# A change to a kernel

A Trainium2 kernel in Tile for eight cores. Each change is traced through the code before it is run; then its result is given, and at the end why.

## The inputs

From the reference program:

~~~python
D_MODEL = 1024
BATCH = 1
SEQ = 512
DEPTH = 1
N_META = 16
FOURIER_GROUPS = 4
FOURIER_GROUP_DIM = 128
FOURIER_WIDTH = FOURIER_GROUPS * FOURIER_GROUP_DIM
CONV_HEADS = 8
CONV_HEAD_DIM = 64
CONV_WIDTH = CONV_HEADS * CONV_HEAD_DIM
CONV_TAPS = 3
N_BRANCHES = 2
D_FF = 2816
RMS_EPS = 1e-6
IN_COLS = FOURIER_WIDTH + 3 * CONV_WIDTH + N_BRANCHES * D_MODEL
DILATED_PATTERNS = ((128, 1), (512, 4), (2048, 16))
N_GROUPS = len(DILATED_PATTERNS)
HEADS_PER_GROUP = 4
N_HEADS_A = N_GROUPS * HEADS_PER_GROUP
HEAD_DIM = 128
QKV_WIDTH = N_HEADS_A * HEAD_DIM
ATTN_OUT = HEADS_PER_GROUP * HEAD_DIM
CONV_DIM = D_MODEL
CONV_WIDTH_2 = 31
FFN_CONV_WIDTH = 3
N_BUCKETS = 32
MAX_DISTANCE = 2048
IN_WIDTH = 3 * QKV_WIDTH + 2 * CONV_DIM + 2 * D_MODEL
LN_EPS = 1e-5
NEG_INF = -1e30
_drawn_inputs = setup_float32
def setup_float32(seed=0):
    out = dict(first_inputs(seed))
    for name, value in second_inputs(seed + 1).items():
        if name != "x":
            out[name + "_2"] = value
    return out
def setup_float32(seed=0):
    import zlib
    import numpy as np
    out = dict(_drawn_inputs(seed))
    spreads = {}
    factors = {'b_gates': 8.0,
     'conv_b_mix': 7.19,
     'g_mix_post': 3.018,
     'g_ffn_pre': 2.872,
     'conv_b_ffn': 5.981,
     'g_ffn_post': 14.79,
     'b_gate_2': 38.48,
     'conv_ln_b_2': 55.926,
     'ffn_conv_b_2': 23.197,
     'rel_bias_2': 3.258,
     'conv_dw_b_2': 31.187,
     'conv_ln_g_2': 23.206,
     'norm_mix_pre_2': 4.672,
     'norm_mix_post_2': 17.342,
     'norm_ffn_pre_2': 4.257,
     'norm_ffn_post_2': 19.8}
    for name, (base, spread) in spreads.items():
        noise = np.random.default_rng([zlib.crc32(name.encode()), seed]).standard_normal(out[name].shape)
        drawn = base * np.exp(spread * noise) if base else spread * noise
        out[name] = __import__('jax').numpy.asarray(drawn.astype(out[name].dtype))
    for name, factor in factors.items():
        out[name] = (out[name] * factor).astype(out[name].dtype)
    return out
def setup_inputs():
    return {k: jnp.asarray(v).astype(jnp.bfloat16) for k, v in setup_float32(0).items()}
~~~

## The kernel

This version passes the check below. Parts that the changes do not touch are left out, as marked.

~~~python
import numpy as np
import ml_dtypes
import concourse.bass as bass
from concourse import mybir
from concourse.libnrt import ArmIdentity
from concourse.replica_groups import get_dma_mask_from_physical, get_hbm_peer
BF = mybir.dt.bfloat16
F32 = mybir.dt.float32
HF = mybir.dt.float16
I32 = mybir.dt.int32
ALU = mybir.AluOpType
ACTF = mybir.ActivationFunctionType
AX = mybir.AxisListType
ET = mybir.EngineType
D = 1024
L1 = 528
NEG = -1e30
GROUP = [list(range(8))]
def input_shard_spec():
    return {
        "w_down": (None, ("core_a", "core_b", "hbm"), None),
        "w_down_2": (None, ("core_a", "core_b", "hbm"), None),
    }
def _bf(a):
    return np.ascontiguousarray(np.asarray(a, np.float32)).astype(ml_dtypes.bfloat16)
def _dft_tables():
    c = np.arange(128)
    ang = 2 * np.pi * ((c[:, None] * c[None, :]) % 128) / 128
    feat = np.concatenate([np.cos(ang), np.sin(ang)], 1) / np.sqrt(128.0)
    t = np.arange(L1)
    seq = np.zeros((2, L1, 2, 264))
    for hf in range(2):
        tp = (15 + 64 * np.arange(8)[:, None] + 33 * hf + np.arange(33)[None, :]).reshape(-1)
        a = 2 * np.pi * ((t[:, None] * tp[None, :]) % L1) / L1
        seq[hf, :, 0] = np.cos(a) / np.sqrt(L1)
        seq[hf, :, 1] = -np.sin(a) / np.sqrt(L1)
    return feat.astype(np.float16), seq.reshape(2 * L1, 528).astype(np.float16)
def _bucket(dist):
    d = np.maximum(dist, 1).astype(np.float32)
    large = 16 + (np.log(d / np.float32(16)) / np.float32(np.log(2048 / 16)) * np.float32(16)).astype(np.int32)
    large = np.minimum(large, 31)
    return np.where(dist < 16, dist, large)
def _bias_tables():
    dist = 543 - np.arange(800)
    valid = dist >= 0
    b = _bucket(np.maximum(dist, 0))
    onehot = np.zeros((32, 800))
    onehot[b[valid], np.arange(800)[valid]] = 1.0
    mask = np.full((3, 800), NEG)
    mask[0][valid & (dist <= 128)] = 0.0
    mask[1][valid & (dist % 4 == 0)] = 0.0
    mask[2][valid & (dist % 16 == 0)] = 0.0
    return _bf(onehot), _bf(mask)
def kernel(tc, ins, outs):
    nc = tc.nc
    out = outs[0]
    pid = nc.partition_id()
    hf = pid % 2
    g4 = pid // 2
    feat_np, seq_np = _dft_tables()
    onehot_np, mask_np = _bias_tables()
# ... lines 62 to 66 left out
    bvec_d = nc.dram_tensor("bvec_scratch", [3, 768], BF)
    sb = tc.sbuf_pool(name="sb", bufs=1)
    psp = tc.psum_pool(name="ps", bufs=8)
    with sb as P, psp as PS, tc.manual_schedule(engines={ET.Activation, ET.Pool, ET.SP}):
        def T(shape, dt, name, tag=None):
            return P.tile(shape, dt, name=name, tag=tag or name)
        def bank(dt=F32):
            return PS.tile([128, 512 if dt == F32 else 1024], dt, name="bank", tag="bank")
        mm = nc.tensor.matmul
        V = nc.vector
        A = nc.scalar
        G = nc.gpsimd
        def bc(ap, shape):
            return ap.to_broadcast(shape)
        NP, ND = 11, 14
        def after(dma, gate):
            tc.add_manual_dep(
                dma.ins, gate.ins.name,
                mybir.DependencyInfo(mybir.DependencyClass.Sync, mybir.DependencyReason.DATA),
                reason="keep prefetch behind the exchange",
            )
        tick = T([128, 8], F32, "tick")
        nticks = [0]
        def mark():
            i = nticks[0]
            nticks[0] += 1
            return G.memset(tick[:, i:i + 1], 0.0)
        def win(base, steps):
            return bass.AP(base.tensor, base.offset, [list(base.ap[0])] + [list(q) for q in steps])
        def r8(name):
            return ins[name][0].rearrange("(k p) -> k p", p=128)
        LNEXP = "natural_log_exp_and_others"
        A.preload_act_table_set(LNEXP)
# ... lines 100 to 113 left out
        identf = T([128, 128], F32, "identf")
        def warm(src, n, cols):
            ps = bank()
            for _ in range(n):
                mm(ps[:, :cols], onesh[:], src, start=True, stop=True)
        xt = T([128, 5, D], BF, "xt", "xt")
        x2 = ins["x"][0]
        vg = T([8, 128], BF, "vg")
        nc.scalar.dma_start(out=idf[:], in_=ident_d[:, :])
        nc.sync.dma_start(out=xt[:, 0, :], in_=x2[0:128, :])
        nc.scalar.dma_start(out=xt[0:16, 4, :], in_=ins["meta_tokens"][:, :])
        for i in range(1, 4):
            nc.sync.dma_start(out=xt[:, i, :], in_=x2[128 * i:128 * i + 128, :])
        G.dma_start(out=vg[:], in_=r8("g_mix_pre"))
        warm(win(onesh[:], [(0, 4), (1, 128)]), 8, 512)
        def wcols(t, src, off, n):
            return nc.sync.dma_start(
                out=t, in_=src[:, bass.ds(off, n)].rearrange("(k p) n -> p k n", p=128)
            )
        w1 = ins["w_in"][0]
        w1s = {}
        w1t = T([128, 8, 768], BF, "w1t", "w1t")
# ... lines 136 to 141 left out
        v0 = T([6, 128], BF, "v0")
        G.dma_start(out=v0[0:2, :], in_=ins["b_gates"][0, bass.ds(pid * 256, 256)].rearrange("(a p) -> a p", p=128))
        G.dma_start(out=v0[2:5, :], in_=ins["conv_w_mix"][0][:, bass.ds(g4 * 128, 128)])
        G.dma_start(out=v0[5:6, :], in_=ins["conv_b_mix"][:, bass.ds(g4 * 128, 128)])
        G.dma_start(out=feat[:], in_=feat_d[:, :])
        wcols(w1s["v"], w1, g4 * 128 + 1536, 128)
        wcols(w1s["b"], w1, g4 * 128 + 1024, 128)
        nc.sync.dma_start(
            out=seq[:, 0:4], in_=seq_d[bass.ds(hf * L1, 512), :].rearrange("(i p) (a t) -> p i a t", p=128, a=2)
        )
        nc.sync.dma_start(
            out=seq[0:16, 4], in_=seq_d[bass.ds(hf * L1 + 512, 16), :].rearrange("p (a t) -> p a t", a=2)
        )
        wcols(w1t[:, :, 512:768], w1, pid * 256 + 2048, 256)
        def wfull(src, kt, name, tag, parts=2):
            t = T([128, kt, D], BF, name, tag)
            w = D // parts
            for q in range(parts):
                d = nc.sync.dma_start(out=t[:, :, w * q:w * q + w], in_=src[:, w * q:w * q + w].rearrange("(k p) n -> p k n", p=128))
                if q == 0:
                    first = d
            return t, first
        def wup_load(src, name):
            t = T([128, 8, 2, 352], BF, name, "wup")
            first = None
            for a in range(2):
                d = nc.sync.dma_start(
                    out=t[:, :, a, :],
                    in_=src[:, bass.ds(pid * 352 + 2816 * a, 352)].rearrange("(k p) n -> p k n", p=128),
                )
                first = first or d
            return t, first
        def wdown_load(src, name):
            t = T([128, 3, D], BF, name, "wdown")
            d = nc.sync.dma_start(out=t[:, 0:2, :], in_=src[0:256, :].rearrange("(k p) n -> p k n", p=128))
            nc.sync.dma_start(out=t[0:96, 2, :], in_=src[256:352, :])
            return t, d
        wc, _ = wfull(ins["w_conv_out"][0], 4, "wc", "w4b")
        xo = T([66, D], BF, "xo")
        V.memset(xo[64:66, :], 0.0)
        nc.sync.dma_start(out=xo[0:1, :], in_=ins["meta_tokens"][15:16, :])
        nc.sync.dma_start(out=xo[1:65, :], in_=x2[bass.ds(pid * 64, 64), :])
        wf, _ = wfull(ins["w_fourier"][0], 4, "wf", "w4a")
        relb = T([32, 12], BF, "relb")
        nc.sync.dma_start(out=relb[:], in_=ins["rel_bias_2"][:, :])
        onehot = T([32, 768], BF, "onehot")
        nc.sync.dma_start(out=onehot[:], in_=onehot_d[:, bass.ds(32 - hf * 32, 768)])
        bmask = T([3, 768], BF, "bmask", "qT")
        nc.sync.dma_start(out=bmask[:], in_=bmask_d[:, bass.ds(32 - hf * 32, 768)])
        gnames = ["g_mix_post", "g_ffn_pre", "g_ffn_post", "norm_mix_pre_2", "norm_mix_post_2", "norm_ffn_pre_2",
                  "norm_ffn_post_2", "conv_ln_g_2", "conv_ln_b_2"]
        v1a = T([24, 128], BF, "v1a")
        v1b = T([82, 128], BF, "v1b")
        for i in range(3):
            G.dma_start(out=v1a[8 * i:8 * i + 8, :], in_=r8(gnames[i]))
        def convvec(wn, bn, name, eng):
            v = T([8, 352], BF, name)
            w = ins[wn][0][:, bass.ds(pid * 352, 3168)]
            for a in range(2):
                eng.dma_start(out=v[3 * a:3 * a + 3, :], in_=w[:, 2816 * a:2816 * a + 352])
            b = ins[bn][0, bass.ds(pid * 352, 3168)]
            eng.dma_start(out=v[6:8, :], in_=bass.AP(b.tensor, b.offset, [[2816, 2], [1, 352]]))
            return v
        v2a = convvec("conv_w_ffn", "conv_b_ffn", "v2a", G)
        wo1 = T([128, 8, D], BF, "wo1", "w8")
        def wo1_piece(q):
            sl = slice(256 * q, 256 * q + 256)
            return nc.sync.dma_start(out=wo1[:, :, sl], in_=ins["w_out"][0][:, sl].rearrange("(k p) n -> p k n", p=128))
        wo1_piece(0)
        wo1_piece(1)
        for i in range(3, 9):
            nc.sync.dma_start(out=v1b[8 * i - 24:8 * i - 16, :], in_=r8(gnames[i]))
        nc.sync.dma_start(out=v1b[48:79, :], in_=ins["conv_dw_w_2"][0][:, bass.ds(pid * 128, 128)])
        nc.sync.dma_start(out=v1b[79:80, :], in_=ins["conv_dw_b_2"][:, bass.ds(pid * 128, 128)])
        nc.sync.dma_start(out=v1b[80:82, :], in_=ins["b_gate_2"][0, bass.ds(pid * 256, 256)].rearrange("(a p) -> a p", p=128))
        class Exchange:
            def __init__(self, dsts, mode):
                self.dsts, self.n = dsts, 0
                self.mode = [mode] * len(dsts) if isinstance(mode, str) else mode
                self.incs = {}
            def __enter__(self):
                self.cm = tc.collective(replica_groups=GROUP, shared_outs=list(self.dsts), sems=len(self.dsts))
                self.cc = self.cm.__enter__()
                return self
            def __exit__(self, *e):
                return self.cm.__exit__(*e)
            def send(self, i, src):
                kw = {"rearrange": "R p S f -> S p R f"} if self.mode[i] == "a2a" else {"repeat": "R p f -> S p R f"}
                self.incs[i] = self.cc.remote_dma_broadcast_einops(self.dsts[i], src, remote_sem=self.cc.sems[i], **kw)
            def send_pair(self, i, src, slot):
                for arm in tc.SwitchCoreId([ET.Pool], n=128):
                    peer = get_hbm_peer(arm.pa)
                    dst = slot(arm.logical % 2)
                    own = get_dma_mask_from_physical(arm.pa.phys, arm.pa.phys)
                    for to, rid, mask in ((peer.peer_pid, peer.peer_routing_id, peer.peer_dma_mask), (arm.pa.pnc, arm.pa.rid, own)):
                        self.cc.remote_dma(dst, src, remote_sem=self.cc.sems[i], pid=to, routing_id=rid, dma_engine_mask=mask)
                    self.incs[i] = peer.peer_dma_mask.bit_count() + own.bit_count()
            def send_root(self, parts):
                place = {a.logical: a.pa for a in (ArmIdentity(k, n=128) for k in range(128))}
                for arm in tc.SwitchCoreId([ET.Pool], n=128):
                    rank = arm.logical % 8
                    base = arm.logical - rank
                    route = [get_dma_mask_from_physical(place[base + r].phys, place[base].phys) for r in range(8)]
                    to = place[base]
                    for i, src, slot in parts:
                        self.cc.remote_dma(slot(rank), src, remote_sem=self.cc.sems[i], pid=to.pnc, routing_id=to.rid,
                                           dma_engine_mask=route[rank])
                    if rank == 0:
                        for i, _, _ in parts:
                            self.cc.wait_inc(self.cc.sems[i], sum(m.bit_count() for m in route), acquire=[self.dsts[i]])
            def wait(self, i):
                self.cc.wait_inc(self.cc.sems[i], self.incs[i], acquire=[self.dsts[i]])
        def transpose_vec(src, rows, cols, name):
            ps = bank(BF)
            nc.tensor.transpose(ps[:cols, :rows], src, ident[:rows, :rows])
            t = T([128, rows], F32, name)
            V.tensor_copy(t[:cols, :], ps[:cols, :rows])
            return t
# ... lines 260 to 267 left out
        def squares(tiles):
            for i in tiles:
                n = 128 if i < 4 else 16
                A.activation(junk[:n, :], xt[:n, i, :], ACTF.Square, accum_out=ss[:n, i:i + 1])
# ... lines 272 to 280 left out
        for dt in range(8):
            if dt in (2, 5, 7):
                A.activation(hT[:, dt, 0:528], pst8[dt][:, 0:528], ACTF.Copy, scale=cg0[:, dt:dt + 1])
            else:
                V.tensor_scalar(hT[:, dt, 0:528], pst8[dt][:, 0:528], cg0[:, dt:dt + 1], None, ALU.mult)
        for k in range(8):
            V.tensor_copy(hTw[:, k], win(hT[:, k, bass.ds(hf * 33 + 14, 483)], [(64, 8), (1, 35)]))
        squares((3,))
        lns = T([128, 5], F32, "lns")
# ... lines 290 to 292 left out
        for i in range(5):
            n = 128 if i < 4 else 16
            V.tensor_scalar(dg[:n, i, :n], ident[:n, :n], rst0[:n, i:i + 1], None, ALU.mult)
        uT = T([128, L1], HF, "uT", "ubuf0")
        psu = []
# ... lines 298 to 302 left out
        def cvb(nm, a, n):
            ps = bank()
            w = n * 8
            for k in range(8):
                mm(ps[:, :w], w1s[nm][:, k, :], hTw[:, k, :, a:a + n], start=k == 0, stop=k == 7)
            return ps[:, :w].rearrange("p (s f) -> p s f", s=8)
# ... lines 309 to 321 left out
        rsw = T([128, 8, 35], F32, "rsw", "tD")
        V.tensor_copy(rsw[:], win(rsb[:, bass.ds(hf * 33 + 14, 483)], [(64, 8), (1, 35)]))
        rsw2 = T([128, 8, 35], F32, "rsw2", "tA")
        G.tensor_tensor(rsw2[:], rsw[:], rsw[:], ALU.mult)
# ... lines 326 to 352 left out
        def gv(name):
            i = gnames.index(name)
            return c1a[:, 8 * i:8 * i + 8] if i < 3 else c1b[0][:, 8 * i - 24:8 * i - 16]
        e1 = T([128, 8, 165], HF, "e1")
        e1f = T([128, 8, 33], HF, "e1f")
        with Exchange([e1[:], e1f[:]], "a2a") as ex:
# ... lines 359 to 364 left out
                    gt = T([128, 4, 66], F32, "gt%d%d" % (gi, h), ("tB", "resB")[h])
                    V.tensor_tensor(gt[:], ps[:, :264].rearrange("p (s f) -> p s f", s=4),
                                    win(rsb[:, 15 + 256 * h:15 + 256 * h + 258], [(64, 4), (1, 66)]), ALU.mult)
                    A.activation(s1[:, 4 * h:4 * h + 4, 33 + 66 * gi:99 + 66 * gi], gt[:], ACTF.Sigmoid, bias=c0[:, gi:gi + 1])
            A.preload_act_table_set(LNEXP)
            ex.send(0, s1[:])
            res = T([128, 8, 66], F32, "res", "resA")
            for q in range(2):
                ps = bank(BF)
                for d4 in range(4):
                    dt = 4 * q + d4
                    nc.tensor.transpose(ps[:, 66 * d4:66 * d4 + 66], xo[:, 128 * dt:128 * dt + 128], ident[:66, :66])
                V.tensor_copy(res[:, 4 * q:4 * q + 4, :], ps[:, :264].rearrange("p (a b) -> p a b", a=4))
            psy = bank()
            for i in range(5):
                n = 128 if i < 4 else 16
                for a in range(2):
                    mm(psy[:, :264], pq[:n, i, 128 * a:128 * a + 128], seq[:n, i, a, :], start=(i == 0 and a == 0), stop=(i == 4 and a == 1))
            V.tensor_copy(s1f[:], psy[:, :264].rearrange("p (s f) -> p s f", s=8))
            ex.send(1, s1f[:])
            mk = mark()
            ex.wait(0)
            ex.wait(1)
        for q in (2, 3):
            dma = wo1_piece(q)
            if q == 2:
                after(dma, mk)
        wup1, _ = wup_load(ins["w_up"][0], "wup1")
        v2b = convvec("ffn_conv_w_2", "ffn_conv_b_2", "v2b", nc.sync)
        def stat(sq, n, eps, name, dt=HF):
            ps = bank()
            for k in range(8):
                mm(ps[:, :n], onesh[:], sq[:, k, :], start=k == 0, stop=k == 7)
            st = T([128, n], F32, name + "s", "std%d" % n)
            A.activation(st[:], ps[:, :n], ACTF.Ln, bias=eps[:], scale=1.0 / D)
            rs = T([128, n], dt, name + "r", "rstd%d%s" % (n, "" if dt == HF else "f"))
            A.activation(rs[:], st[:], ACTF.Exp, scale=-0.5)
            return rs
        def half_copy(r, n, name):
            t = T([128, 8, n], HF, name, "r16")
            A.activation(t[:], r, ACTF.Copy)
            return t
        def blocks(n):
            return ((0, 17), (17, 16), (33, 17), (50, 16)) if n == 66 else ((0, 16), (16, 16), (32, 16), (48, 16))
        def eblock(e, n, b):
            o, w = blocks(n)[b]
            return e[:, 64 * o:64 * (o + w)].rearrange("p (r k f) -> p r k f", r=8, k=8)
        def norm_boundary(groups, n, gpost, gpre, res_in, res16, ex, dst, name):
            with tc.manual_schedule(engines={ET.DVE}):
                sq = T([128, 8, n], BF, name + "sq", "sq")
                t1 = T([128, 8, n], HF, name + "t1", "tC")
                for d0, dn, y in groups:
                    sl = slice(d0, d0 + dn)
                    A.activation(sq[:, sl, :], y, ACTF.Square)
                    V.tensor_tensor(t1[:, sl, :], y, bc(gpost[:, sl].unsqueeze(2), [128, dn, n]), ALU.mult)
                rs = stat(sq, n, eps6, name)
                warm(sq[:].rearrange("p a b -> p (a b)")[:, :512], 4, 512)
                sq2 = T([128, 8, n], BF, name + "sq2", "sq2")
                r16 = T([128, 8, n], HF, name + "r16", "t2h")
                hg = T([128, 8, n], HF, name + "hg", "tD")
                hs = (slice(0, 4), slice(4, 8))
                for sl in hs:
                    V.tensor_tensor(t1[:, sl], t1[:, sl], bc(rs[:].unsqueeze(1), [128, 4, n]), ALU.mult)
                for sl in hs:
                    V.tensor_tensor(r16[:, sl], t1[:, sl], res16[:, sl], ALU.add)
                    if sl.start == 0:
                        A.activation(sq2[:, sl], r16[:, sl], ACTF.Square)
                    else:
                        V.tensor_tensor(sq2[:, sl], r16[:, sl], r16[:, sl], ALU.mult)
                    G.tensor_tensor(hg[:, sl], r16[:, sl], bc(gpre[:, sl].unsqueeze(2), [128, 4, n]), ALU.mult)
                rs2 = stat(sq2, n, eps6, name + "b")
                warm(sq2[:].rearrange("p a b -> p (a b)")[:, :512], 4, 512)
                for b, (o, w) in enumerate(blocks(n)):
                    d = dst[:, 8 * o:8 * (o + w)]
                    V.tensor_tensor(d.rearrange("p (k f) -> p k f", k=8), hg[:, :, o:o + w], bc(rs2[:, o:o + w].unsqueeze(1), [128, 8, w]), ALU.mult)
                    ex.send(b, d)
                    warm(d, 5, 8 * w)
                new = T([128, 8, n], F32, name + "res", {"n1": "resB", "n3": "resA", "n5": "resB"}[name])
                V.tensor_tensor(new[:], t1[:], res_in, ALU.add)
                return new
        def tok_mm(w, kts, rhs, n, split=False, grouped=False, at=None):
            banks = [bank(), bank()]
            if split:
                for ps in banks:
                    mm(ps[:, :4 * n], zeros[:], onesh[:, 0:1].to_broadcast([128, 4 * n]), start=True, stop=False)
            for ks in (range(0, 4), range(4, 8)) if split else (range(kts),):
                for dt in range(8):
                    if at and at[0] == dt:
                        at[1]()
                    c = n * (dt % 4)
                    for k in ks:
                        mm(banks[dt // 4][:, c:c + n], w[:, k, 128 * dt:128 * dt + 128], rhs(k), start=not split and k == 0,
                           stop=k == kts - 1 and (not split or dt % 4 == 3))
            halves = [ps[:, :4 * n].rearrange("p (a b) -> p a b", a=4) for ps in banks]
            return halves if not grouped else [(0, 4, halves[0]), (4, 4, halves[1])]
        def gather_pieces(t):
            n = t.shape[-1] // 64
            return [t[:, 64 * o:64 * (o + w)].rearrange("p (r f) -> p r f", r=8) for o, w in blocks(n)]
        res16 = half_copy(res[:], 66, "res16")
        yb = tok_mm(wc, 4, lambda k: e1[:, 2 * k:2 * k + 2, 0:33], 66)
        ya = tok_mm(wf, 4, lambda k: e1f[:, 2 * k:2 * k + 2, :], 66)
        mg1 = T([128, 8, 66], HF, "mg1", "mg")
        ma = T([128, 8, 66], HF, "ma1", "tA")
        mb = T([128, 8, 66], HF, "mb1", "tB")
        def gview(e, lo, n, branch, h):
            return e[:, 4 * branch + 2 * h:4 * branch + 2 * h + 2, lo:lo + 2 * n].rearrange("p r (a f) -> p r a f", a=2)
        def pairs(ap):
            return ap.rearrange("p (r a) f -> p r a f", a=2)
# ... lines 473 to 475 left out
        for h in range(2):
            sl = slice(4 * h, 4 * h + 4)
            V.tensor_tensor(pairs(ma[:, sl, :]), gview(e1, 33, 66, 0, h), pairs(ya[h]), ALU.mult)
            V.tensor_tensor(mg1[:, sl, :], ma[:, sl, :], mb[:, sl, :], ALU.add)
        mx = tok_mm(wo1, 8, lambda k: mg1[:, k, :], 66, grouped=True)
        h2 = T([128, 8 * 66], HF, "h2", "hs")
        e2 = T([128, 64 * 66], HF, "e2", "big_e")
        with Exchange(gather_pieces(e2), "ag") as ex:
            r1 = norm_boundary(mx, 66, gv("g_mix_post"), gv("g_ffn_pre"), res[:], res16, ex, h2, "n1")
            mk = mark()
            A.preload_act_table_set("gelu_apprx_tanh_and_others")
            for b in range(4):
                ex.wait(b)
        msz = (128, 128, 96)
        def ffn_vecs(v, name):
            c = T([128, 3, 8], F32, name)
            for i, n in enumerate(msz):
                ps = bank(BF)
                nc.tensor.transpose(ps[:n, :8], v[:, 128 * i:128 * i + n], ident[:8, :8])
                V.tensor_copy(c[:n, i, :], ps[:n, :8])
            dgf = T([96, 6, 96], HF, name + "dg")
            for j in range(6):
                V.tensor_scalar(dgf[:, j, :], ident[:96, :96], c[:96, 2, j:j + 1], None, ALU.mult)
            return c, dgf
        tapw = lambda k: c1b[0][:, 48 + k:49 + k]
        diag = T([128, NP, 128], BF, "diag", "w1t")
        bv = T([3, 768], BF, "bv")
        vecs = {}
        def block1_tables():
            vecs["a"] = ffn_vecs(v2a, "c2a")
            c1b.append(transpose_vec(v1b[:], 82, 128, "c1b"))
            V.tensor_scalar(c1b[0][:, 32:48], c1b[0][:, 32:48], 0.25, None, ALU.mult)
            V.tensor_scalar(c1b[0][:, 48:79], c1b[0][:, 48:79], 0.5, None, ALU.mult)
            V.tensor_scalar(c1b[0][:, 80:82], c1b[0][:, 80:82], 0.5, None, ALU.mult)
            for h in range(2):
                ps = bank()
                rel3 = win(relb[:, bass.ds(g4, 9)], [(4, 3)])
                mm(ps[:3, :384], rel3, onehot[:, 384 * h:384 * h + 384], start=True, stop=True)
                V.tensor_tensor(bv[:, 384 * h:384 * h + 384], ps[:3, :384], bmask[:, 384 * h:384 * h + 384], ALU.add)
        wdn1, dma = wdown_load(ins["w_down"][0], "wdn1")
        after(dma, mk)
        w2 = ins["w_in_2"][0]
        w2k = T([128, 8, 3, 128], BF, "w2k")
        w2v = T([128, 8, 3, 128], BF, "w2v")
        w2r = {nm: T([128, 8, 128], BF, "w2" + nm) for nm in ("cv", "cg")}
        w2g = T([128, 8, 256], BF, "w2g")
        w2q = T([128, 8, 3, 128], BF, "w2q", "w4b")
        for nm, off in (("cg", 5632), ("cv", 4608)):
            wcols(w2r[nm][:], w2, pid * 128 + off, 128)
        def bias_tables():
            nc.sync.dma_start(out=bvec_d[:, :], in_=bv[:])
        KR = {(0, 0): (0, 256), (0, 1): (0, 256), (0, 2): (0, 256), (1, 0): (0, 512), (1, 1): (0, 512), (1, 2): (0, 512)}
        btab = {}
        for (t, g), (k0, kn) in KR.items():
            bt = T([128, kn], BF, "bt%d%d" % (t, g))
            btab[t, g] = bt
        def mid_ffn1():
            block1_tables()
            bias_tables()
            wcols(w2g[:], w2, pid * 256 + 6656, 256)
            for g in range(3):
                wcols(w2k[:, :, g, :], w2, g4 * 128 + (1536 + 512 * g), 128)
        def late_loads(gate):
            for g in range(3):
                d = wcols(w2q[:, :, g, :], w2, g4 * 128 + 512 * g, 128)
                if g == 0:
                    after(d, gate)
            for (t, g), (k0, kn) in KR.items():
                o = 288 - 256 * t + k0
                base = bvec_d[g:g + 1, o:o + 1]
                nc.sync.dma_start(out=btab[t, g][:], in_=bass.AP(base.tensor, base.offset, [[64, 4], [1, 32], [1, kn]]))
        def ffn(wup, wdn, e, evac, vkey, name, mid, side):
            n = e.shape[-1] // 64
            fT = T([128, 3, 512], HF, name + "f", "fT")
            bufs = {}
            psu = {}
            def up_block(i, b):
                m = msz[i]
                o, w = blocks(n)[b]
                eb = eblock(e, n, b)
                if b % 2 == 0:
                    psu[i] = [bank(), bank()]
                for a in range(2):
                    v = psu[i][a][:m, :4 * n].rearrange("p (r f) -> p r f", r=8)[:, :, o - n // 2 * (b // 2):][:, :, :w]
                    for k in range(8):
                        mm(v, wup[:, k, a, 128 * i:128 * i + m], eb[:, :, k, :], start=k == 0, stop=k == 7)
            def up_evac(i, q):
                for a in range(2):
                    if q == 0:
                        bufs[i, a] = T([128, 514], HF, name + "buf%d%d" % (i, a), "ubuf%d" % (2 * (i % 2) + a))
                    evac(bufs[i, a], psu[i][a], msz[i], q)
            def up(i, q):
                up_block(i, 2 * q)
                up_block(i, 2 * q + 1)
                up_evac(i, q)
            acc = {}
            def taps(i):
                m = msz[i]
                for a in range(2):
                    buf = bufs[i, a]
                    cc = cvec[:, i, :]
                    ac = T([128, 512], F32, name + "acc%d%d" % (i, a), "uacc%d" % (2 * (i % 2) + a))
                    G.tensor_scalar(ac[:m, :], buf[:m, 0:512], cc[:m, 3 * a:3 * a + 1], cc[:m, 6 + a:7 + a], ALU.mult, ALU.add)
                    V.scalar_tensor_tensor(ac[:m, :], buf[:m, 1:513], cc[:m, 3 * a + 1:3 * a + 2], ac[:m, :], ALU.mult, ALU.add)
                    V.scalar_tensor_tensor(ac[:m, :], buf[:m, 2:514], cc[:m, 3 * a + 2:3 * a + 3], ac[:m, :], ALU.mult, ALU.add)
                    acc[i, a] = ac
            def glu(i):
                m = msz[i]
                ge = T([128, 512], HF, name + "ge%d" % i, "ge%d" % (i % 2))
                A.activation(ge[:m, :], acc[i, 0][:m, :], ACTF.Gelu_apprx_tanh)
                V.tensor_tensor(fT[:m, i, :], ge[:m, :], acc[i, 1][:m, :], ALU.mult)
            def last(i):
                m = msz[i]
                pcs = []
                for a in range(2):
                    pc = bank()
                    for j in range(3):
                        mm(pc[:m, :512], dgf[:m, 3 * a + j, :m], bufs[i, a][:m, j:j + 512], start=j == 0, stop=j == 2)
                    pcs.append(pc)
                ge = T([128, 512], HF, name + "ge%d" % i, "ge%d" % (i % 2))
                A.activation(ge[:m, :], pcs[0][:m, :], ACTF.Gelu_apprx_tanh, bias=cvec[:m, i, 6:7])
                V.scalar_tensor_tensor(fT[:m, i, :], pcs[1][:m, :], cvec[:m, i, 7:8], ge[:m, :], ALU.add, ALU.mult)
            mid()
            cvec, dgf = vecs[vkey]
            up_block(0, 0)
            up_block(1, 0)
            for i in range(2):
                up_block(i, 1)
                up_evac(i, 0)
            up(0, 1)
            taps(0)
            up(1, 1)
            up(2, 0)
            glu(0)
            taps(1)
            up(2, 1)
            last(2)
            glu(1)
            extra = side()
            A.preload_act_table_set(LNEXP)
            sd = T([128, 8, 8, 64], HF, name + "sd", "xt")
            rd = T([128, 8, 512], HF, name + "rd", "big_r")
            PC = ((0, 2), (2, 2), (4, 2), (6, 1), (7, 1))
            with Exchange([rd[:, :, 64 * d0:64 * (d0 + dn)] for d0, dn in PC], "a2a") as ex:
                for dt in range(8):
                    for s0, sn in ((0, 8),) if dt < 7 else ((0, 4), (4, 4)):
                        ps = bank()
                        for i in range(3):
                            m = msz[i]
                            mm(ps[:, :64 * sn], wdn[:m, i, 128 * dt:128 * dt + 128], fT[:m, i, 64 * s0:64 * (s0 + sn)], start=i == 0, stop=i == 2)
                        src = ps[:, :64 * sn].rearrange("p (s f) -> p s f", s=sn)
                        if dt % 2 == 0 or s0:
                            A.activation(sd[:, s0:s0 + sn, dt, :], src, ACTF.Copy)
                        else:
                            V.tensor_copy(sd[:, s0:s0 + sn, dt, :], src)
                    for i, (d0, dn) in enumerate(PC):
                        if d0 + dn == dt + 1:
                            ex.send(i, sd[:, :, d0:d0 + dn, :].rearrange("p s k f -> p s (k f)"))
                mk = mark()
                groups = []
                for i, (d0, dn) in enumerate(PC):
                    ex.wait(i)
                    if i == 0:
                        warm(sd[:, 0, 0:4, :].rearrange("p k f -> p (k f)"), 3, 256)
                    ps = bank()
                    for r in range(8):
                        mm(ps[:, :64 * dn], identh[:], rd[:, r, 64 * d0:64 * (d0 + dn)], start=r == 0, stop=r == 7)
                    groups.append((d0, dn, ps[:, :64 * dn].rearrange("p (a b) -> p a b", a=dn)))
            return groups, mk, extra
        def evac1(buf, ps, m, q):
            v = ps[:m, :264].rearrange("p (s f) -> p s f", s=8)
            o = buf[:m, 1:513].rearrange("p (s f) -> p s f", s=8)
            if q == 0:
                A.activation(o[:, :, 0:32], v[:, :, 1:33], ACTF.Copy)
                A.activation(buf[:m, 0:1], v[:, 0, 0:1], ACTF.Copy)
            else:
                A.activation(o[:, :, 32:64], v[:, :, 0:32], ACTF.Copy)
                A.activation(buf[:m, 513:514], ident[:m, 0:1], ACTF.Copy, scale=0.0)
        def evac2(buf, ps, m, q):
            v = ps[:m, :256].rearrange("p (s f) -> p s f", s=8)
            A.activation(buf[:m, 2:514].rearrange("p (s f) -> p s f", s=8)[:, :, 32 * q:32 * q + 32], v, ACTF.Copy)
            if q == 0:
                A.activation(buf[:m, 0:2], ident[:m, 0:2], ACTF.Copy, scale=0.0)
        def r1h_of():
            for k in range(NP):
                G.tensor_scalar(diag[:, k, :], ident[:], tapw(k), 0.0, ALU.mult, ALU.add)
            return half_copy(r1[:, :, 1:65], 64, "r1h")
        def mid_ffn2():
            vecs["b"] = ffn_vecs(v2b, "c2b")
        f1, mk, r1h = ffn(wup1, wdn1, e2, evac1, "a", "f1", mid_ffn1, r1h_of)
        for g in range(3):
            d = wcols(w2v[:, :, g, :], w2, g4 * 128 + (3072 + 512 * g), 128)
            if g == 0:
                after(d, mk)
        h3 = T([128, 8 * 64], HF, "h3", "hs")
        e4 = T([128, 64 * 64], HF, "e4", "big_e")
        with Exchange(gather_pieces(e4), "ag") as ex:
            r2 = norm_boundary(f1, 64, gv("g_ffn_post"), gv("norm_mix_pre_2"), r1[:, :, 1:65], r1h, ex, h3, "n3")
            mk = mark()
            A.preload_act_table_set("exp_and_others")
            for b in range(4):
                ex.wait(b)
        late_loads(mk)
        wpw = T([128, 8, D], BF, "wpw", "w8b")
        wat = T([128, 4, D], BF, "wat", "w4a")
        wo2 = T([128, 8, D], BF, "wo2", "w8")
        def quarters(t, src, qs, gate=None):
            for n, q in enumerate(qs):
                d = nc.sync.dma_start(out=t[:, :, 256 * q:256 * q + 256], in_=src[0][:, 256 * q:256 * q + 256].rearrange("(k p) n -> p k n", p=128))
                if n == 0 and gate is not None:
                    after(d, gate)
        quarters(wpw, ins["conv_pw_w_2"], (0, 1))
        def proj(w, rhs, n=512):
            ps = bank()
            for k in range(8):
                mm(ps[:, :n], w(k), rhs(k), start=k == 0, stop=k == 7)
            return ps
        e4b = e4[:].rearrange("p (b r k f) -> p b r k f", b=4, r=8, k=8)
        full = lambda k: e4b[:, :, :, k, :].rearrange("p b r f -> p r b f")
        s5c = T([128, 8, 64], HF, "s5c")
        s5g = T([128, 8, 128], HF, "s5g", "s1")
# ... lines 697 to 715 left out
        for b in range(2):
            V.tensor_copy(hq[:, :, :, 16 * b:16 * b + 16].rearrange("p k r f -> p r k f"), win(e4[:, bass.ds(hf * 2048 + 1024 * b, 1024)], [(128, 8), (16, 8), (1, 16)]))
        accD = T([128, 512], F32, "accD", "uacc1")
        accE = T([128, 512], F32, "accE", "fT")
# ... lines 720 to 722 left out
        def pool_taps(n):
            for _ in range(n):
                k = ptaps.pop(0)
                first = k == NP + ND
                G.tensor_scalar((accP if first else tmpP)[:], cb[:, k:k + 512], tapw(k), 0.0, ALU.mult, ALU.add)
                if not first:
                    G.tensor_tensor(accP[:], accP[:], tmpP[:], ALU.add)
# ... lines 730 to 733 left out
        def dve_taps(n):
            for _ in range(n):
                if dtaps:
                    k = dtaps.pop(0)
                    ac = (accD, accE)[(k - NP) % 2]
                    V.scalar_tensor_tensor(ac[:], cb[:, k:k + 512], tapw(k), ac[:], ALU.mult, ALU.add)
# ... lines 740 to 743 left out
        for g in range(3):
            ps = proj(lambda k: w2k[:, k, g, :], lambda k: hq[:, k].rearrange("p r f -> p (r f)"), 256)
            A.activation(kvs[:, 256 * g:256 * g + 256], ps[:, :256], ACTF.Copy)
        for i in range(2):
            ps = proj(lambda k: hq[:, k, 4 * i:4 * i + 4, :].rearrange("p r f -> p (r f)"), lambda k: w2v[:, k].rearrange("p g n -> p (g n)"), 384)
            A.activation(kvs[:, 768 + 384 * i:1152 + 384 * i], ps[:, :384], ACTF.Copy)
        r2h = half_copy(r2[:], 64, "r2h")
        ex = Exchange([kv[:], e5c[:], e5g[:], e5o[:]], ["pair", "a2a", "a2a", "a2a"])
        ex.__enter__()
        ex.send_pair(0, kvs[:], lambda h: kv[:, h, :])
        mk = mark()
        quarters(wpw, ins["conv_pw_w_2"], (2, 3), mk)
        pool_taps(len(ptaps))
        psc = bank()
# ... lines 758 to 763 left out
        ex.send(1, s5c[:])
        mk = mark()
        quarters(wat, ins["w_attn_out_2"], (0, 1, 2, 3), mk)
        quarters(wo2, ins["w_out_2"], (0, 1, 2, 3))
        for g in range(3):
            ps = proj(lambda k: w2q[:, k, g, :], lambda k: hq[:, k].rearrange("p r f -> p (r f)"), 256)
            A.activation(qT[:, g, :], ps[:, :256], ACTF.Copy, scale=float(128 ** -0.5))
        ex.wait(0)
# ... lines 772 to 787 left out
        def negmax(t):
            ngm = T([128, 1], F32, "ngm%d" % t)
            V.tensor_reduce(ngm[:], sc[t][1][:], AX.X, ALU.max, negate=True)
            sc[t] = (sc[t][0], ngm, T([128, 3], F32, "sums%d" % t), [])
        def exps(t, gs):
            banks, ngm, sums, prs = sc[t]
            for g in gs:
                k0, kn = KR[t, g]
                pr = T([128, 512], HF, "pr%d%d" % (t, g), ("pr%d" % g) if t == 0 else ("ge0", "ge1", "ubuf0")[g])
                A.activation(pr[:, :kn], banks[g][:, :kn], ACTF.Exp, bias=ngm[:], accum_out=sums[:, g:g + 1])
                prs.append(pr)
        def recip(t):
            den = T([128, 1], F32, "den%d" % t)
            V.reduce_sum(den[:], sc[t][2][:], AX.X)
            rden = T([128, 1], F32, "rden%d" % t)
            V.reciprocal(rden[:], den[:])
            rdens[t] = rden
        rdens, obs = {}, {}
        keys = {t: [(g, b // (1 + t), b % (1 + t)) for g in range(3) for b in range(KR[t, g][1] // 128)] for t in range(2)}
        def trans(t, g):
            n0 = sum(KR[t, gg][1] // 128 for gg in range(g))
            pr = sc[t][3][g]
            kn = KR[t, g][1]
            pst = bank(HF)
            nk = kn // 128
            for b in range(nk):
                nc.tensor.transpose(pst[:, 128 * b:128 * b + 128], pr[:, 128 * b:128 * b + 128], identh[:])
            V.tensor_copy(ptt[:, 6 * t + n0:6 * t + n0 + nk, :], pst[:, :kn].rearrange("p (a b) -> p a b", a=nk))
        def pvmm(t):
            tiles = keys[t]
            po = bank()
            for i, (g, q, rt) in enumerate(tiles):
                v0 = 768 + 384 * rt + 128 * g
                mm(po[:, :128], ptt[:, 6 * t + i, :], kv[:, q, v0:v0 + 128], start=i == 0, stop=i == len(tiles) - 1)
            ob = T([128, 128], HF, "ob%d" % t)
            V.tensor_scalar(ob[:], po[:, :128], rdens[t][:], 0.5, ALU.mult, ALU.mult)
            obs[t] = ob
        def outt(t):
            pot = bank(HF)
            nc.tensor.transpose(pot[:, :128], obs[t][:], identh[:])
            V.tensor_copy(s5o[:, 4 * t:4 * t + 4, :], pot[:, :128].rearrange("p (s f) -> p s f", s=4))
        def gates(i, ks, ps):
            for k in ks:
                mm(ps[:, :], w2g[:, k, 128 * i:128 * i + 128], full(k), start=k == 0, stop=k == 7)
        def gate_tanh(i, ps):
            A.activation(s5g[:, :, 64 * i:64 * i + 64], ps[:, :].rearrange("p (s f) -> p s f", s=8), ACTF.Tanh,
                         bias=c1b[0][:, 80 + i:81 + i], scale=0.5)
# ... lines 835 to 867 left out
        def ln_scale(sl, eng):
            eng.tensor_tensor(xg[:, sl], xg[:, sl], bc(rsc[:].unsqueeze(1), [128, 4, 64]), ALU.mult)
            eng.tensor_tensor(xg[:, sl], xg[:, sl], bc(gv("conv_ln_b_2")[:, sl].unsqueeze(2), [128, 4, 64]), ALU.add)
        def ln_silu(sl):
            V.scalar_tensor_tensor(cs[:, sl], th[:, sl], 1.0, xg[:, sl], ALU.add, ALU.mult)
        def newton(it):
            V.tensor_tensor(nt[:], nv[:], ny[:], ALU.mult)
            yield
            V.tensor_tensor(nt[:], nt[:], ny[:], ALU.mult)
            yield
            V.scalar_tensor_tensor((rsc if it == 1 else ny)[:], nt[:], 1.5, ny[:], ALU.subtract, ALU.mult)
            yield
# ... lines 880 to 882 left out
        for g, _ in enumerate(newton(0)):
            trans(0, g)
        gates(0, range(5, 8), pg0)
        for i, _ in enumerate(newton(1)):
# ... lines 887 to 906 left out
        pvmm(1)
        yc2 = tok_mm(wpw, 8, lambda k: cs[:, k, :], 64, at=(3, lambda: outt(1)))
        tail.__exit__(None, None, None)
        ex.send(3, s5o[:])
        mk = mark()
        wup2, first = wup_load(ins["w_up_2"][0], "wup2")
        after(first, mk)
        wdn2, _ = wdown_load(ins["w_down_2"][0], "wdn2")
        ex.wait(2)
        mg2 = T([128, 8, 64], HF, "mg2", "mg")
        ma2 = T([128, 8, 64], HF, "ma2", "tA")
        mb2 = T([128, 8, 64], HF, "mb2", "tB")
        for h in range(2):
            sl = slice(4 * h, 4 * h + 4)
            V.scalar_tensor_tensor(pairs(mb2[:, sl, :]), gview(e5g, 0, 64, 1, h), 1.0, pairs(yc2[h]), ALU.add, ALU.mult)
        ex.wait(3)
        ex.__exit__(None, None, None)
        ya2 = tok_mm(wat, 4, lambda k: e5o[:, 2 * k:2 * k + 2, :], 64)
        for h in range(2):
            sl = slice(4 * h, 4 * h + 4)
            V.scalar_tensor_tensor(pairs(ma2[:, sl, :]), gview(e5g, 0, 64, 0, h), 1.0, pairs(ya2[h]), ALU.add, ALU.mult)
            V.tensor_tensor(mg2[:, sl, :], ma2[:, sl, :], mb2[:, sl, :], ALU.add)
        mx2 = tok_mm(wo2, 8, lambda k: mg2[:, k, :], 64, True, True)
        h4 = T([128, 8 * 64], HF, "h4", "hs")
        e6 = T([128, 64 * 64], HF, "e6", "big_e")
        with Exchange(gather_pieces(e6), "ag") as ex:
            r3 = norm_boundary(mx2, 64, gv("norm_mix_post_2"), gv("norm_ffn_pre_2"), r2[:], r2h, ex, h4, "n5")
            A.preload_act_table_set("gelu_apprx_tanh_and_others")
            for b in range(4):
                ex.wait(b)
        ef = T([64, 8 * D], BF, "ef", "w8")
        def residual_rows():
            G.memset(ef[:], 0.0)
            t = T([64, D], F32, "rT", "w8b")
            for h in range(2):
                ps = bank()
                for d4 in range(4):
                    nc.tensor.transpose(ps[:64, 128 * d4:128 * d4 + 128], r3[:, 4 * h + d4, :], identf[:])
                V.tensor_copy(t[:, 512 * h:512 * h + 512], ps[:64, :])
            return t
        f2, _, rT = ffn(wup2, wdn2, e6, evac2, "b", "f2", mid_ffn2, residual_rows)
        fin = T([64, D], BF, "fin", "xo")
        parts = (slice(0, 256), slice(256, 512), slice(512, 1024))
        efs = [ef[:, 8 * c.start:8 * c.stop].rearrange("p (r f) -> p r f", r=8) for c in parts]
        with Exchange(efs, "ag") as ex:
            sq = T([128, 8, 64], BF, "n7sq", "sq")
            t1 = T([128, 8, 64], HF, "n7t1", "tC")
            gpost = gv("norm_ffn_post_2")
            pst = [bank(HF), bank(HF)]
            pss = bank()
            for d0, dn, y in f2:
                sl = slice(d0, d0 + dn)
                A.activation(sq[:, sl, :], y, ACTF.Square)
                V.tensor_tensor(t1[:, sl, :], y, bc(gpost[:, sl].unsqueeze(2), [128, dn, 64]), ALU.mult)
                for k in range(d0, d0 + dn):
                    mm(pss[:64, :1], sq[:, k, :], onesh[:, 0:1], start=k == 0, stop=k == 7)
                for k in range(d0, d0 + dn):
                    nc.tensor.transpose(pst[k // 4][:64, 128 * (k % 4):128 * (k % 4) + 128], t1[:, k, :], identh[:])
            ln7 = T([64, 1], F32, "ln7")
            A.activation(ln7[:], pss[:64, :1], ACTF.Ln, bias=eps6[:64], scale=1.0 / D)
            rs7 = T([64, 1], F32, "rs7")
            A.activation(rs7[:], ln7[:], ACTF.Exp, scale=-0.5)
            for h in range(2):
                for a, b in ((0, 256), (256, 512)) if h == 0 else ((0, 512),):
                    V.scalar_tensor_tensor(fin[:, 512 * h + a:512 * h + b], pst[h][:64, a:b], rs7[:], rT[:, 512 * h + a:512 * h + b], ALU.mult, ALU.add)
            ex.send_root([(i, fin[:, cols], lambda r, i=i: efs[i][:, r]) for i, cols in enumerate(parts)])
        for i, cols in enumerate(parts):
            (nc.scalar if i == 1 else nc.sync).dma_start(out=out[0].rearrange("(r p) f -> p r f", p=64)[:, :, cols], in_=efs[i])
~~~

## The check

Each version is built for the chip and then run in the instruction-level simulator with its race detector on. The run must end, and the outputs must be finite and agree with the reference within bounds. A version can fail by a data race, a semaphore race, a deadlock, NaN or inf, wrong values, a read of memory that it has not written, or a refusal by the build. The simulator fills memory that was never written with NaN and refuses most reads of bytes that still belong to an earlier tile. Tile gives a tile its slot at its first write; tiles of one tag take their slots in the order in which the code first writes them, while other ready work may be reordered; a deadlock over slots is found when the kernel is built.

## Change 1, to the kernel above

~~~diff
--- before.py
+++ after.py
@@ -209,11 +209,6 @@
             return nc.sync.dma_start(out=wo1[:, :, sl], in_=ins["w_out"][0][:, sl].rearrange("(k p) n -> p k n", p=128))
         wo1_piece(0)
         wo1_piece(1)
-        for i in range(3, 9):
-            nc.sync.dma_start(out=v1b[8 * i - 24:8 * i - 16, :], in_=r8(gnames[i]))
-        nc.sync.dma_start(out=v1b[48:79, :], in_=ins["conv_dw_w_2"][0][:, bass.ds(pid * 128, 128)])
-        nc.sync.dma_start(out=v1b[79:80, :], in_=ins["conv_dw_b_2"][:, bass.ds(pid * 128, 128)])
-        nc.sync.dma_start(out=v1b[80:82, :], in_=ins["b_gate_2"][0, bass.ds(pid * 256, 256)].rearrange("(a p) -> a p", p=128))
         class Exchange:
             def __init__(self, dsts, mode):
                 self.dsts, self.n = dsts, 0
@@ -390,6 +385,11 @@
             if q == 2:
                 after(dma, mk)
         wup1, _ = wup_load(ins["w_up"][0], "wup1")
+        for i in range(3, 9):
+            nc.sync.dma_start(out=v1b[8 * i - 24:8 * i - 16, :], in_=r8(gnames[i]))
+        nc.sync.dma_start(out=v1b[48:79, :], in_=ins["conv_dw_w_2"][0][:, bass.ds(pid * 128, 128)])
+        nc.sync.dma_start(out=v1b[79:80, :], in_=ins["conv_dw_b_2"][:, bass.ds(pid * 128, 128)])
+        nc.sync.dma_start(out=v1b[80:82, :], in_=ins["b_gate_2"][0, bass.ds(pid * 256, 256)].rearrange("(a p) -> a p", p=128))
         v2b = convvec("ffn_conv_w_2", "ffn_conv_b_2", "v2b", nc.sync)
         def stat(sq, n, eps, name, dt=HF):
             ps = bank()
@@ -438,7 +438,8 @@
                     d = dst[:, 8 * o:8 * (o + w)]
                     V.tensor_tensor(d.rearrange("p (k f) -> p k f", k=8), hg[:, :, o:o + w], bc(rs2[:, o:o + w].unsqueeze(1), [128, 8, w]), ALU.mult)
                     ex.send(b, d)
-                    warm(d, 5, 8 * w)
+                    if b < 2:
+                        warm(d, 5, 8 * w)
                 new = T([128, 8, n], F32, name + "res", {"n1": "resB", "n3": "resA", "n5": "resB"}[name])
                 V.tensor_tensor(new[:], t1[:], res_in, ALU.add)
                 return new
@@ -502,7 +503,6 @@
         bv = T([3, 768], BF, "bv")
         vecs = {}
         def block1_tables():
-            vecs["a"] = ffn_vecs(v2a, "c2a")
             c1b.append(transpose_vec(v1b[:], 82, 128, "c1b"))
             V.tensor_scalar(c1b[0][:, 32:48], c1b[0][:, 32:48], 0.25, None, ALU.mult)
             V.tensor_scalar(c1b[0][:, 48:79], c1b[0][:, 48:79], 0.5, None, ALU.mult)
@@ -531,7 +531,6 @@
             btab[t, g] = bt
         def mid_ffn1():
             block1_tables()
-            bias_tables()
             wcols(w2g[:], w2, pid * 256 + 6656, 256)
             for g in range(3):
                 wcols(w2k[:, :, g, :], w2, g4 * 128 + (1536 + 512 * g), 128)
@@ -544,7 +543,7 @@
                 o = 288 - 256 * t + k0
                 base = bvec_d[g:g + 1, o:o + 1]
                 nc.sync.dma_start(out=btab[t, g][:], in_=bass.AP(base.tensor, base.offset, [[64, 4], [1, 32], [1, kn]]))
-        def ffn(wup, wdn, e, evac, vkey, name, mid, side):
+        def ffn(wup, wdn, e, evac, vkey, name, early, mid, side):
             n = e.shape[-1] // 64
             fT = T([128, 3, 512], HF, name + "f", "fT")
             bufs = {}
@@ -595,13 +594,14 @@
                 ge = T([128, 512], HF, name + "ge%d" % i, "ge%d" % (i % 2))
                 A.activation(ge[:m, :], pcs[0][:m, :], ACTF.Gelu_apprx_tanh, bias=cvec[:m, i, 6:7])
                 V.scalar_tensor_tensor(fT[:m, i, :], pcs[1][:m, :], cvec[:m, i, 7:8], ge[:m, :], ALU.add, ALU.mult)
-            mid()
+            early()
             cvec, dgf = vecs[vkey]
             up_block(0, 0)
             up_block(1, 0)
             for i in range(2):
                 up_block(i, 1)
                 up_evac(i, 0)
+            mid()
             up(0, 1)
             taps(0)
             up(1, 1)
@@ -660,9 +660,12 @@
             for k in range(NP):
                 G.tensor_scalar(diag[:, k, :], ident[:], tapw(k), 0.0, ALU.mult, ALU.add)
             return half_copy(r1[:, :, 1:65], 64, "r1h")
-        def mid_ffn2():
+        def early_ffn1():
+            vecs["a"] = ffn_vecs(v2a, "c2a")
+            bias_tables()
+        def early_ffn2():
             vecs["b"] = ffn_vecs(v2b, "c2b")
-        f1, mk, r1h = ffn(wup1, wdn1, e2, evac1, "a", "f1", mid_ffn1, r1h_of)
+        f1, mk, r1h = ffn(wup1, wdn1, e2, evac1, "a", "f1", early_ffn1, mid_ffn1, r1h_of)
         for g in range(3):
             d = wcols(w2v[:, :, g, :], w2, g4 * 128 + (3072 + 512 * g), 128)
             if g == 0:
@@ -944,7 +947,7 @@
                     nc.tensor.transpose(ps[:64, 128 * d4:128 * d4 + 128], r3[:, 4 * h + d4, :], identf[:])
                 V.tensor_copy(t[:, 512 * h:512 * h + 512], ps[:64, :])
             return t
-        f2, _, rT = ffn(wup2, wdn2, e6, evac2, "b", "f2", mid_ffn2, residual_rows)
+        f2, _, rT = ffn(wup2, wdn2, e6, evac2, "b", "f2", early_ffn2, lambda: None, residual_rows)
         fin = T([64, D], BF, "fin", "xo")
         parts = (slice(0, 256), slice(256, 512), slice(512, 1024))
         efs = [ef[:, 8 * c.start:8 * c.stop].rearrange("p (r f) -> p r f", r=8) for c in parts]
~~~

### Trace

1. The diff, in its order.
   - The nine `v1b` loads (rows 0:48, 48:79, 79:80, 80:82) on `nc.sync` move from before the class `Exchange` to after `wup_load(ins["w_up"][0], "wup1")`.
   - `norm_boundary`: `warm(d, 5, 8 * w)` runs only for `b < 2`, so two `bank` tiles fewer per call.
   - `block1_tables` loses `vecs["a"] = ffn_vecs(v2a, "c2a")`.
   - `mid_ffn1` loses `bias_tables()`.
   - `ffn` gains the parameter `early`. `early()` runs where `mid()` ran, and `mid()` runs after the q=0 evacuations of tiles 0 and 1.
   - New `early_ffn1` calls `ffn_vecs(v2a, "c2a")` and `bias_tables()`. New `early_ffn2` holds the `v2b` tables. Both call sites pass an `early` and a `mid`.

2. The `v1b` loads. The rows are 8i-24 to 8i-16 for i=3 (0:8), i=5 (16:24) and i=8 (40:48), then 48:79, 79:80, 80:82: all 82 rows. Does anything read them before the new place? The printed reader is `transpose_vec(v1b[:], 82, 128, "c1b")` in `block1_tables`, called from `mid()`, which is traced after the loads. The transposing matmul waits for the DMAs through the tile dependency. The source arrays are inputs. The loads now queue on SP behind `wo1_piece(2)`, gated by `after(dma, mk)`. That mark is a Pool memset after `ex.send(1, s1f[:])` and needs nothing from `v1b`, so no cycle forms.

3. Is `c1b` used between its old and new place? In `norm_boundary` "n1", `gv("g_mix_post")` and `gv("g_ffn_pre")` have indices 0 and 1, both taken from `c1a`. `tapw` appears in `r1h_of`, run by `side()` after `mid()`. The gv uses with index 3 and above come from "n3" on, after `ffn` returns. Each printed use follows the append.

4. The warm hunk. For n=66 the blocks are (0,17), (17,16), (33,17), (50,16). Blocks 0 and 1 still issue five matmuls of widths 136 and 128 into a scratch bank; blocks 2 and 3 issue none. No one reads those banks, and `ex.send(b, d)` still runs for all four b. Only heat of the array is affected.

5. `ffn_vecs` in `early`. `cvec, dgf = vecs[vkey]` follows `early()`. For "a", `early_ffn1` sets `vecs["a"]`; for "b", `early_ffn2` sets `vecs["b"]`. Both keys exist. `v2a` and `v2b` are loaded long before. The call site of f2 has eight arguments plus the side: `wup2, wdn2, e6, evac2, "b", "f2", early_ffn2, lambda: None, residual_rows`, nine for nine parameters.

6. PSUM slots with `mid()` in its new place. `up_block(0, 0)` takes two banks, `up_block(1, 0)` two more: four live. Both are filled by `up_block(i, 1)` and read by `up_evac(i, 0)` on ScalarE. `mid()` then asks for one bank for the transpose and two for the 384-column products, seven of eight at most even if no evacuation has ended. The `bv` adds and the transpose copy are VectorE reads that free them without needing `mid`'s successors. `up(0, 1)` takes two more once earlier ones are released. No wait closes a ring.

7. `bias_tables`. Its body is `nc.sync.dma_start(out=bvec_d[:, :], in_=bv[:])`. Who writes `bv`? The tile is made by `bv = T([3, 768], BF, "bv")`, and the only write is `V.tensor_tensor(bv[:, 384 * h:384 * h + 384], ps[:3, :384], bmask[...], ALU.add)` for h=0 (columns 0:384) and h=1 (384:768), inside `block1_tables`. Before the change `mid_ffn1` ran `block1_tables()` and then `bias_tables()`. Now the call order in `ffn` is:
   - `early()`: `ffn_vecs`, then the DMA that reads `bv[0:3, 0:768]`;
   - four up blocks and two evacuations;
   - `mid()`: `block1_tables()`, which writes `bv`.

8. Could an omitted line write `bv` first? The stretch from the definition of `bv` to `f1, mk, r1h = ffn(...)` is printed whole, and `bv` has its own tag "bv", so no other tile's write stands in. Could scheduling put the add before the DMA? Dependencies come from traced order: the read is traced before the write, so the write becomes a write-after-read that follows the DMA. SP is under `manual_schedule` as well, which keeps the DMA at its traced place. No order lets 3 × 1536 bytes of `bv` be filled in time. A tile gets its slot at its first write, so at the DMA the tile has none.

9. Consequence downstream. `late_loads` reads `bvec_d` into the `btab` tiles, and no second store to `bvec_d` follows. Even if the first read were let through, it would carry the NaN fill, or another tile's bytes, into the attention biases. The table values computed in `mid()` never reach DRAM. This touches every core on the first execution.

10. Remaining places. `w2g` and `w2k` loads keep their own tags and precede their readers. `diag` takes tag "w1t" in `side()`, unchanged. `relb`, `onehot` and `bmask` are loaded at the start; `bmask` shares "qT" with the later `qT`, first written after ffn1, so its read in `mid()` still comes first. No semaphore of an `Exchange` changes.

11. Weighing. Steps 2 to 6 and 10 close. Steps 7 and 8 give a fault that is certain on every schedule: a DMA reads `bv` before its only writer, so unwritten memory is read. The NaN in scores and output would be the later effect of the same read. Whether the build or the simulator speaks up, the fault named is a read of a never-written tile. The forecast is a failure of that kind.

Verdict before the run: it reads memory that it has not written, or goes out of bounds (chance of passing: 3 in 100).

### Result

The version read memory that it had not written, or went out of bounds.

~~~text
concourse.bass_interp.WorkerFailure: Worker process crashed during simulation: 3 (exit code 1), 4 (exit code 1), 5 (exit code 1), 7 (exit code 1)
Worker 3 raised RuntimeError: Attempt to read data for sbuf tensor bv_708 (id: 77) accessed memory that's uninitialized
(The other workers' errors are in this exception's `raised`, and on stderr.)
~~~

## Trying a fix

Step 7 found it: bv_708 (id: 77) is the tile `bv`, and the uninitialized read is the store in `bias_tables()`. Workers 3, 4, 5 and 7 crashed; only worker 3's error is printed. Moving the products into `bias_tables` keeps the store early and leaves `c1b` in `mid()`.

~~~diff
--- before.py
+++ after.py
@@ -508,9 +508,4 @@
             V.tensor_scalar(c1b[0][:, 48:79], c1b[0][:, 48:79], 0.5, None, ALU.mult)
             V.tensor_scalar(c1b[0][:, 80:82], c1b[0][:, 80:82], 0.5, None, ALU.mult)
-            for h in range(2):
-                ps = bank()
-                rel3 = win(relb[:, bass.ds(g4, 9)], [(4, 3)])
-                mm(ps[:3, :384], rel3, onehot[:, 384 * h:384 * h + 384], start=True, stop=True)
-                V.tensor_tensor(bv[:, 384 * h:384 * h + 384], ps[:3, :384], bmask[:, 384 * h:384 * h + 384], ALU.add)
         wdn1, dma = wdown_load(ins["w_down"][0], "wdn1")
         after(dma, mk)
@@ -524,4 +519,9 @@
             wcols(w2r[nm][:], w2, pid * 128 + off, 128)
         def bias_tables():
+            for h in range(2):
+                ps = bank()
+                rel3 = win(relb[:, bass.ds(g4, 9)], [(4, 3)])
+                mm(ps[:3, :384], rel3, onehot[:, 384 * h:384 * h + 384], start=True, stop=True)
+                V.tensor_tensor(bv[:, 384 * h:384 * h + 384], ps[:3, :384], bmask[:, 384 * h:384 * h + 384], ALU.add)
             nc.sync.dma_start(out=bvec_d[:, :], in_=bv[:])
         KR = {(0, 0): (0, 256), (0, 1): (0, 256), (0, 2): (0, 256), (1, 0): (0, 512), (1, 1): (0, 512), (1, 2): (0, 512)}
~~~

Both adds now cover columns 0:384 and 384:768 before the SP store is traced, so all of `bv` is written. Their inputs `relb`, `onehot` and `bmask` are loaded at the start and need nothing from `v1b`. The two banks move ahead of the up blocks and are freed by VectorE; `mid()` then needs one bank beside four. No tile is added. The remaining risk is a fault elsewhere that the early crash hid, which seems small. Chance of passing: 92 in 100.

The patched version passed the check.

The pass confirms that `bv` is filled before the `bvec_d` store and that this bank order builds without a deadlock; the patched version was not run on a chip. The patch cures the fault and adds no more order than the store needs. It gives up only the late place of the two products, which now stand before the up blocks. The printed code shows no other place to mend.

## Why change 1 failed

The rule comes from the check: memory that was never written may not be read by a DMA store such as this one. Tile derives its dependencies from the traced order, so a write traced after the store can only be held behind it. Before the change, `mid_ffn1` ran `block1_tables()` directly before `bias_tables()`, and that call order alone protected the store.

A chip would be harmed too, by the code: `bvec_d` would take whatever bytes lie in that SBUF slot, `late_loads` would read them into the `btab` tiles, and no later store replaces them (not run on a chip).

The trace in hindsight. The forecast was right, and for the real cause. Step 7 decided it by listing the call order in `ffn`; step 8 closed the escapes through another writer or a reordering.

One statement is not supported: step 6 says seven of eight banks at most. Its four plus three make seven, but it leaves out the three transpose banks that `ffn_vecs` takes in `early()`, so seven is no upper bound. Those three are freed by VectorE copies that need nothing from the up blocks or `mid()`, so the count gives no deadlock, and the verdict does not rest on it.

The result settles the doubt left open in step 11: the build went through and the simulator refused the read. That every core is touched rests on the shared code, since the message lists four workers. The patched version does not test the bank count in step 6: it moves the two product banks to `early()` and leaves only the transpose bank in `mid()`. Its pass shows that this other placement has no deadlock.

To carry over. When a helper is split into an early and a late part, list for each moved read, a DMA store included, the instructions that write the bytes it reads on the chip, and check that they are still traced before it; Tile orders accesses by the trace and will not bring a later write forward.
